# A change to a kernel

A Trainium2 kernel in raw Bass. Each change is traced through the code before it is run; then its result is given, and at the end why.

## The inputs

From the reference program:

~~~python
D_MODEL = 1024
BATCH = 1
SEQ = 512
DEPTH = 1
D_MIX = 2 * D_MODEL
D_POOL = D_MIX // 2
D_MLSTM = D_MIX - D_POOL
POOL_WINDOWS = (2, 4, 8, 16)
N_POOL_GROUPS = len(POOL_WINDOWS)
POOL_GROUP_DIM = D_POOL // N_POOL_GROUPS
N_HEADS = 4
HEAD_DIM = D_MLSTM // N_HEADS
QKV_BLOCK = 4
N_QKV_BLOCKS = D_MLSTM // QKV_BLOCK
CONV_WIDTH = 5
CHUNK = 128
N_DIRS = 2
EPS = 1e-6
NEG_INF = -1e30
DEPTH_2 = 2
N_MIXERS = 2
HEAD_DIM_2 = 64
ROPE_THETA = 10000.0
NORM_EPS = 1e-6
NSA_HEADS = 16
NSA_KV_HEADS = 4
CMP_LEN = 32
CMP_STRIDE = 16
CMP_HIDDEN = 256
SLC_LEN = 64
SLC_TOPK = 16
WIN_LEN = 512
FORCE_BONUS = 1e4
SLC_Q_CHUNK = 16
NSA_IN_DIM = NSA_HEADS * HEAD_DIM_2 + 6 * NSA_KV_HEADS * HEAD_DIM_2 + 3 * NSA_HEADS
SWA_HEADS = 16
SWA_KV_HEADS = 2
SWA_WINDOW = 128
SWA_IN_DIM = SWA_HEADS * HEAD_DIM_2 + 2 * SWA_KV_HEADS * HEAD_DIM_2
Q_BLOCK = 128
D_FF = 2816
CONV_WIDTH_2 = 3
N_A = (DEPTH_2 + 1) // 2
N_B = DEPTH_2 // 2
_drawn_inputs = setup_inputs
def setup_inputs(seed=0):
    out = dict(first_inputs(seed))
    for name, value in second_inputs(seed + 1).items():
        if name != "x":
            out[name + "_2"] = value
    return out
def setup_inputs(seed=0):
    import zlib
    import numpy as np
    out = dict(_drawn_inputs(seed))
    spreads = {}
    factors = {'conv_b': 3.187,
     'nsa_cmp_pe_2': 6.799,
     'nsa_gate_b_2': 3.787,
     'swa_b_qkv_2': 2.982,
     'swa_sinks_2': 59.28,
     'swa_b_o_2': 23.921,
     'ffn_conv_b_2': 3.977,
     'norm_mix_2': 6.056,
     'norm_ffn_2': 2.712,
     'norm_final_2': 7.768}
    for name, (base, spread) in spreads.items():
        noise = np.random.default_rng([zlib.crc32(name.encode()), seed]).standard_normal(out[name].shape)
        drawn = base * np.exp(spread * noise) if base else spread * noise
        out[name] = __import__('jax').numpy.asarray(drawn.astype(out[name].dtype))
    for name, factor in factors.items():
        out[name] = (out[name] * factor).astype(out[name].dtype)
    return out
~~~

## The kernel

This version passes the check below. Parts that the changes do not touch are left out, as marked.

~~~python
from contextlib import ExitStack
import numpy as np
import concourse.bass as bass
from concourse import mybir
F32 = mybir.dt.float32
F32R = mybir.dt.float32r
BF16 = mybir.dt.bfloat16
ALU = mybir.AluOpType
ACT = mybir.ActivationFunctionType
AX = mybir.AxisListType
P = 128
S = 512
NT = S // P
D = 1024
KT = D // P
# ... lines 16 to 23 left out
DH = 64
# ... lines 25 to 28 left out
FF = 2816
FT = FF // P
FTAPS = 3
RAW = 4
SPL = 2
# ... lines 34 to 36 left out
W0, T0, _w, _t = {}, {}, 0, 0
for _name, _n in STAGES:
    W0[_name], T0[_name] = _w, _t
# ... lines 40 to 59 left out
LAST_TILE = {"wo_pool": KT - 1, "wo_m": KT - 1, "nsa_o": KT - 1, "gu0": 2 * FT - 1, "swa_o": KT - 1, "gu1": 2 * FT - 1}
GATED = ["nsa", "gu0", "swa", "gu1"]
LOW_LAST = [("in", 31)] + [(stage, 1) for stage in GATED] + [("wo_m", 2), ("nsa_o", 2), ("swa", 2), ("swa_o", 2)]
LEFT = [4, 5, 6, 7, 2, 3, 0, 1]
def x_left(stage, k):
    return (KT - 1) * EDGES.index(stage) + k + 1
def last_in_bank(bank, stage, n):
    return max((T0[stage] + j for j in range(n) if BANK[T0[stage] + j] == bank), default=-1)
XST = [("in", 8), ("wo_pool", 8), ("wo_m", 8), ("nsa", 8), ("gu0", 8), ("down0", FT),
       ("swa", 8), ("gu1", 8), ("down1", FT)]
X0, _x = {}, 0
for _name, _n in XST:
    X0[_name] = _x
    _x += _n
COLS, _c = {}, 0
for _name, _n in [("g_in", 8), ("g_out", 8), ("pool_scale", 8), ("conv_w", 40), ("conv_b", 8), ("mh", 8),
                  ("skip", 8), ("b_gates", 1), ("g_mix0", 8), ("g_mix1", 8), ("g_ffn0", 8), ("g_ffn1", 8),
                  ("g_fin", 8), ("b_q", 8), ("b_k", 1), ("b_v", 1), ("b_o", 8), ("fcw0", 3 * FT), ("fcw1", 3 * FT),
                  ("fcb0", FT), ("fcb1", FT), ("pe_k", 32), ("pe_v", 32)]:
# ... lines 79 to 81 left out
NROW = 64
LOW_PARTS = [7, 8, 9, 10]
MERGED = {"nsa_o": 3 * KT, "swa_o": NT * KT + 3 * KT}
MERGED_PARTS = {"nsa_o": (6, 7), "swa_o": (0, 6)}
TURNED = [6, 7, 4, 5, 0, 1, 6, 7]
# ... lines 87 to 92 stand in the diff
def key_tiles(i, swa):
    return range(max(i - 1, 0), i + 1) if swa else range(i + 1)
OUT_DVE = 6
class Steps:
    def __init__(self, eng, sem):
# ... lines 98 to 102 left out
    def wait(self, n=None):
        self.eng.wait_ge(self.sem, self.off + (self.n if n is None else n))
def build(nc, a):
    with ExitStack() as ctx:
        def sb(name, shape, dt=F32):
            return ctx.enter_context(nc.sbuf_tensor("sb_" + name, shape, dt))
        def sem(name):
            return ctx.enter_context(nc.semaphore(name))
        R = sb("resid", [P, KT, S])
        XH = sb("x_hi", [P, KT, S], F32R)
        XL = sb("x_lo", [P, KT, S], F32R)
        raw = sb("raw", [P, RAW, KT, P])
        WH = sb("w_hi", [P, SPL, KT, P], F32R)
        WL = sb("w_lo", [P, SPL, KT, P], F32R)
# ... lines 117 to 119 left out
        ones = sb("ones", [P, P])
# ... lines 121 to 123 left out
        rstd = sb("rstd", [P, S])
        small = sb("small", [P, 160])
        PS = ctx.enter_context(nc.psum_tensor("ps", [P, 8, S], F32))
# ... lines 127 to 129 left out
        def rounded(scope, *parts):
            out, at = [], 0
            for name, start, shape in (*parts, ("end", NA, ())):
                if start > at:
                    scope.enter_context(nc.sbuf_tensor(f"sb_up_to_{parts[0][0]}_{name}", [P, start - at], F32))
# ... lines 135 to 147 left out
        def col(name, k=0):
            return cols[:, COLS[name] + k:COLS[name] + k + 1]
# ... lines 150 to 180 left out
        ACOL = carve(o_nm + S, 8, DH)
# ... lines 182 to 189 left out
        SQ, RMS = carve(0, 2, S), carve(1024, S)
# ... lines 191 to 216 left out
        SX = [carve(o1 + 8192 + 512 * i, HQ, CP) for i in range(2)]
        PTC = [carve(o1 + 10240 + 512 * i, 4, P) for i in range(2)]
        assert o2 + 4416 <= NA
        MID = carve(o, FT, S)
        AP_ = carve(o + 11264, 2, S + 2)
# ... lines 222 to 228 stand in the diff
            own, after = (H_R[:, :, HD * n:HD * (n + 1)] for n in (h, min(h + 1, HEADS - 1)))
            return part(C, h), own, after if h < HEADS - 1 else part(K1_R, 0)
        def map_parts(h):
            n = KEPT[h]
            return K1[:, 2 * h:2 * h + 2], K1_R[:, 2 * n:2 * n + 2], K1_R[:, 2 * h:2 * h + 2]
# ... lines 234 to 240 left out
        eps, warm = small[:, 120:121], small[:, 121:122]
        tok_std, tok_rstd = small[:, 0:4], small[:, 4:8]
# ... lines 243 to 256 left out
        tile_split = sem("tile_split")
        tile_used = sem("tile_used")
        freed = sem("freed")
        xh_ready, xl_ready = sem("xh_ready"), sem("xl_ready")
        x_free = sem("x_free")
        sq_ready, sq_acc, sq_sum, std_ready = sem("sq_ready"), sem("sq_acc"), sem("sq_sum"), sem("std_ready")
        gains_ready, ms_ready = sem("gains_ready"), sem("ms_ready")
        rstd_ready = sem("rstd_ready")
# ... lines 265 to 267 left out
        gained = sem("gained")
        out_d, out_p = sem("out_d"), sem("out_p")
        down_added = sem("down_added")
# ... lines 271 to 304 left out
        ff_conv, ff_silu, mid_ready, down_mm = sem("ff_conv"), sem("ff_silu"), sem("mid_ready"), sem("down_mm")
        out_done = sem("out_done")
        rstd_spread, rstd_copied, sq_pairs = sem("rstd_spread"), sem("rstd_copied"), sem("sq_pairs")
        block = ctx.enter_context(nc.Block())
        def psum(bank, n=S):
            return PS[:, bank, 0:n]
        def xst(name):
            return X0[name]
        @block.sync
        def _(sp):
            def constants():
                for dst, name in ((wqkv, "wqkv"), (bdm, "bdm"), (poolw, "pool_w"),
# ... lines 317 to 319 left out
                    sp.dma_start(dst, a[name]).then_inc(consts_in, 16)
            sp.dma_start(R[:, 0, :], a["x"][:, 0, :]).then_inc(x_in[0], 16)
            sp.dma_start(raw[:, 0], a["w"][stored(0)]).then_inc(raw_in[0], 16)
            for k in (2, 4, 6, 7):
                sp.dma_start(R[:, k, :], a["x"][:, k, :]).then_inc(x_in[k], 16)
            sp.dma_start(raw[:, 1], a["w"][stored(1)]).then_inc(raw_in[1], 16)
            sp.dma_start(cols[:, KT:], a["cols"][:, KT:]).then_inc(cols_in, 16)
            for w in range(2, RAW):
                sp.dma_start(raw[:, w], a["w"][stored(w)]).then_inc(raw_in[w], 16)
            sp.wait_ge(zero_set, 3)
            constants()
            for w in range(RAW, NW):
                if w == RAW:
                    sp.wait_ge(w0_lo, 2)
# ... lines 334 to 343 stand in the diff
            nc.gpsimd.memset(eps, EPS).then_inc(zero_set, 1)
            nc.gpsimd.memset(place_w, 0.0).then_inc(zero_set, 1)
            step = Steps(pool, o_step)
            def attention_out(stage, units, v0, swa):
                def weight(v):
# ... lines 349 to 355 left out
                    spread = lambda x: x.unsqueeze(3).broadcast_to([P, 2, pairs, DH])
                    inv = spread(tot[:, v % 2, :, 0:pairs])
# ... lines 358 to 362 left out
                    nc.gpsimd.tensor_tensor(out, inv, spread(g), ALU.mult).then_inc(w_ready, 1)
# ... lines 364 to 366 left out
                pool.wait_ge(tile_used, W0[stage])
                if not swa:
                    pool.wait_ge(cs_out, 2 * NT)
                for u in range(groups):
# ... lines 371 to 400 left out
                    if swa and u in LOW_PARTS:
# ... lines 402 to 407 left out
                        if part == len(LOW_PARTS) - 1:
                            ins.then_inc(tile_split, 1)
# ... lines 410 to 421 left out
            for w in range(1, NW):
# ... lines 423 to 437 left out
                for stage in GATED:
                    if w == W0[stage] + 1:
                        pool.wait_ge(xl_ready, X0[stage] + KT)
                if w == 1:
                    pool.wait_ge(xl_ready, KT)
                if w == W0["wo_m"] + 1:
                    pool.wait_ge(xl_ready, X0["wo_m"] + KT)
                if w == W0["nsa"] + 2:
                    pool.wait_ge(sq_acc, 7 * 3)
# ... lines 447 to 449 left out
                if w == GATES:
                    nc.gpsimd.tensor_tensor(WH[:, w % SPL, :, DH:DH + 3 * HQ], raw[:, w % RAW, :, 0:3 * HQ],
                                            WH[:, w % SPL, :, 0:3 * HQ].bitcast(F32), ALU.subtract).then_inc(tile_split, 1)
                    continue
                nc.gpsimd.tensor_tensor(WL[:, w % SPL], raw[:, w % RAW], WH[:, w % SPL].bitcast(F32), ALU.subtract
# ... lines 455 to 467 stand in the diff
            act.dma_start(cols[:, 0:KT], a["cols"][:, 0:KT]).then_inc(gain_in, 16)
            for k in (1, 3, 5):
                act.dma_start(R[:, k, :], a["x"][:, k, :]).then_inc(x_in[k], 16)
            act.wait_ge(zero_set, 3)
            nc.scalar.copy(warm, eps)
            def high(w):
# ... lines 474 to 476 left out
                if w >= SPL:
                    act.wait_ge(tile_used, w - SPL + 1)
                nc.scalar.copy(WH[:, w % SPL], raw[:, w % RAW]).then_inc(hi_made, 1)
            def square(q, k, ready=None):
                if ready:
                    act.wait_ge(*ready(k))
                if k == 0 and q:
                    act.wait_ge(rstd_ready, q)
                if k >= 3:
                    act.wait_ge(sq_acc, 7 * q + k - 2)
                nc.scalar.activation(SQ[:, k % 2] if k else RMS, R[:, k], ACT.Square).then_inc(sq_ready, 1)
            def times_gain(ready, gain, behind=None, order=range(KT)):
                for n, k in enumerate(order):
                    if behind and k < KT - 1:
                        act.wait_ge(x_free, x_left(behind, k))
                    act.wait_ge(*ready(n))
                    nc.scalar.mul(XH[:, k], R[:, k], col(gain, k)).then_inc(xh_ready, 1)
            def root(q, bank=7):
                nc.scalar.activation(warm, eps, ACT.Sqrt)
                act.wait_ge(sq_sum, q + 1)
                nc.scalar.activation(RMS, psum(bank), ACT.Sqrt, scale=1.0 / D, bias=eps).then_inc(std_ready, 1)
            act.wait_ge(gain_in, 16)
            for k in range(KT):
                act.wait_ge(x_in[k], 16)
                nc.scalar.mul(XH[:, k], R[:, k], col("g_in", k)).then_inc(xh_ready, 1)
                if k == 0:
                    act.wait_ge(raw_in[0], 16)
                    nc.scalar.copy(WH[:, 0, KT // 2:], raw[:, 0, KT // 2:]).then_inc(w0_rest, 1)
# ... lines 505 to 513 left out
            for j in range(1, 32):
                if j == 27:
                    act.wait_ge(pooled_ready, KT)
                    nc.scalar.copy(POOLW_R[:, 1], poolw).then_inc(poolw_hi, 1)
                if j == 31:
                    act.wait_ge(x_low_done, 1)
                    for k in range(KT):
                        nc.scalar.copy(XL[:, k], pooled[:, k]).then_inc(pooled_hi, 1)
                if 3 <= j < 31:
                    high(j + 2)
                if j in (11, 13):
                    n = (j - 11) // 2
                    act.wait_ge(qk_mm, n + 1)
                    nc.scalar.copy(QK[:, 4 * n:4 * n + 4].rearrange("p k a b -> p (k a b)"), psum(7)).then_inc(qk_out, 1)
# ... lines 528 to 538 left out
            act.wait_ge(tile_used, W0["wo_pool"])
            for k in range(KT):
                act.wait_ge(yp_ready, k + 1)
                nc.scalar.copy(XH[:, k], SZ[:, k]).then_inc(xh_ready, 1)
# ... lines 543 to 571 left out
            def decay(h, j):
                act.wait_ge(wd_ready, 2 * (h + 1))
                for d in range(2):
# ... lines 575 to 577 left out
                    bias = ACOL[:, j, 32 * d + h:32 * d + h + 1]
# ... lines 579 to 659 left out
            def compressed_tokens(tokens):
                for n in tokens:
                    for hh in range(2):
# ... lines 663 to 665 left out
                        nc.scalar.activation(out[:, hh, :, 0:CMP], tok[:, :, n % 16, n // 16:n // 16 + CMP], ACT.Identity,
                                             bias=cols[half, COLS["pe_v"] + n:COLS["pe_v"] + n + 1]).then_inc(xv_ready, 1)
# ... lines 668 to 728 left out
            def attention(units, v0, swa, last_query=None):
                def exps(v):
# ... lines 731 to 734 left out
                    for hh in range(2):
                        act.wait_ge(nmax, 2 * v + hh + 1)
                        for r in range(pairs):
                            ins = nc.scalar.activation(PE_[:, v % 2, hh, n * r:n * (r + 1)],
                                                       PS[:, 2 + 2 * (v % 2) + hh, n * r:n * (r + 1)], ACT.Exp, scale=-1.0,
                                                       bias=nmr[:, v % 4, hh, r:r + 1],
# ... lines 741 to 756 left out
                last = v0 + len(units)
# ... lines 758 to 781 left out
            def ffn(layer, q):
                w0, wd = W0[f"gu{layer}"], W0[f"down{layer}"]
# ... lines 784 to 787 left out
                def silu(f):
                    act.wait_ge(ff_conv, layer * FT + f + 1)
                    nc.scalar.activation(SA[:, f % 2], CV[:, f % 2], ACT.Silu).then_inc(ff_silu, 1)
                high(w0 + 3)
                def hidden_high(f):
                    act.wait_ge(mid_ready, layer * FT + f + 1)
                    nc.scalar.copy(XH[:, f % 4], MID[:, f]).then_inc(xh_ready, 1)
                for f in range(1, FT):
                    high(w0 + 2 * f + 2)
                    if f == FT - 1:
                        for n in range(4):
                            act.wait_ge(x_free, x_left(f"gu{layer}", n))
# ... lines 800 to 804 left out
                for f in range(FT):
                    if f < FT - 1:
                        high(wd + f + 2)
                    if f == 6 and layer == 0:
                        act.wait_ge(xl_ready, X0["down0"] + 4)
                        for dst, name in ((cs, "cos"), (sn, "sin")):
                            act.dma_start(dst, a[name]).then_inc(consts_in, 16)
                    if f + 4 < FT:
                        act.wait_ge(tile_used, wd + f + 1)
# ... lines 814 to 826 left out
            nc.scalar.activation(warm, eps, ACT.Sqrt)
            high(W0["swa"] + 4)
            act.wait_ge(sq_sum, 4 + 1)
            nc.scalar.activation(RMS, psum(7), ACT.Sqrt, scale=1.0 / D, bias=eps).then_inc(std_ready, 1)
            def add_bias(j):
                if j in (0, 9):
                    act.wait_ge(freed, T0["swa"] + j + 1)
                    b, bias = TB[:, j // 9], col("b_v") if j == 0 else b_last
                else:
                    act.wait_ge(q_scaled, j)
                    b, bias = psum(BANK[T0["swa"] + j]), col("b_k") if j == 1 else col("b_q", j - 2)
                nc.scalar.activation(b, b, ACT.Identity, bias=bias).then_inc(qb_ready, 1)
# ... lines 839 to 846 left out
            nc.scalar.copy(VS[:, :, 0:2, 0:DH], values).then_inc(tok_out, 1)
            act.wait_ge(sink_ready, 1)
            nc.scalar.activation(VW[:, :, 0:2, 0:DH], values, ACT.Copy, scale=but_first).then_inc(tok_out, 1)
# ... lines 850 to 854 left out
                if v == 0:
                    add_bias(9)
                else:
                    high(W0["swa"] + 11)
            attention(SWA_UNITS, len(NSA_UNITS), True, last_query)
# ... lines 860 to 882 stand in the diff
            def split_rest(x, gain, order=range(KT), at=0):
                for n, k in enumerate(order):
                    dve.wait_ge(xh_ready, X0[x] + at + n + 1)
                    nc.vector.scalar_tensor_tensor(XL[:, k], R[:, k], col(gain, k), XH[:, k].bitcast(F32),
                                                   ALU.mult, ALU.subtract).then_inc(xl_ready, 1)
            def add_square(q, k):
                dve.wait_ge(sq_ready, 8 * q + k + 1)
                if 7 * q + k > 1:
                    dve.wait_ge(sq_acc, 7 * q + k - 1)
                nc.vector.tensor_tensor(RMS, RMS, SQ[:, k % 2], ALU.add).then_inc(sq_acc, 1)
            def add_two_squares(k):
                for n, total in enumerate((RMS, rstd[:])):
                    dve.wait_ge(sq_ready, 8 + 2 * k + n + 1)
                    dve.wait_ge(sq_acc, 7 + max(2 * (k - 2) + n + 1, 0))
                    nc.vector.tensor_tensor(total, total, SQ[:, n], ALU.add).then_inc(sq_acc, 1)
            def inverse(q, out):
                dve.wait_ge(std_ready, q + 1)
                nc.vector.reciprocal(out, RMS).then_inc(rstd_ready, 1)
                dve.wait_ge(rstd_ready, q + 1)
            def product(stage, j):
                dve.wait_ge(tile_used, W0[stage] + j + 1)
                return BANK[T0[stage] + j]
            def lo(stage, k, src):
                dve.wait_ge(xh_ready, X0[stage] + k + 1)
                nc.vector.tensor_tensor(XL[:, k], src, XH[:, k].bitcast(F32), ALU.subtract).then_inc(xl_ready, 1)
            def add_residual(stage, bias=None, tiles=range(KT), behind=None):
                for k in tiles:
                    b = product(stage, k)
                    if bias:
                        ins = nc.vector.scalar_tensor_tensor(R[:, k], psum(b), col(bias, k), R[:, k], ALU.add, ALU.add)
                    else:
                        ins = nc.vector.tensor_tensor(R[:, k], psum(b), R[:, k], ALU.add)
# ... lines 915 to 917 left out
            def norm_tile(k, gain, by):
                nc.vector.scalar_tensor_tensor(R[:, k], R[:, k], col(gain, k), by, ALU.mult, ALU.mult).then_inc(normed, 1)
            dve.wait_ge(raw_in[0], 16)
            halves = (slice(0, KT // 2), slice(KT // 2, KT))
            nc.vector.tensor_copy(WH[:, 0, halves[0]], raw[:, 0, halves[0]]).then_inc(w0_hi, 1)
            dve.wait_ge(gain_in, 16)
            for ks, made in zip(halves, (w0_hi, w0_rest)):
                dve.wait_ge(made, 1)
                nc.vector.tensor_tensor(WL[:, 0, ks], raw[:, 0, ks], WH[:, 0, ks].bitcast(F32), ALU.subtract).then_inc(w0_lo, 1)
# ... lines 927 to 955 left out
            def conv_tile(p, j):
                b = product("in", p)
                nc.vector.tensor_tensor(U[:, j, UPAD:UPAD + S], psum(b), rstd[:], ALU.mult).then_inc(freed, 1)
# ... lines 959 to 1300 left out
            def attention(units, v0, swa, queries=None):
# ... lines 1302 to 1342 left out
                last = v0 + len(units)
# ... lines 1344 to 1367 left out
            def masks_and_sinks():
                step.mark(nc.vector.tensor_scalar(but_first, ident[:, 0:1], -1.0, 1.0, ALU.mult, ALU.add))
                step.mark(nc.vector.tensor_copy(banded[:, 1:P], masks[:, 2, 1:]))
                step.mark(nc.vector.tensor_copy(banded[:, P:2 * P], masks[:, 1]))
                step.mark(nc.vector.memset(banded[:, 0:1], 0.0))
                left, (rest0, rest1) = rows[:, 48:64], (sink_rest[:, 0], sink_rest[:, 1])
                step.mark(nc.vector.memset(oneb[:], 1.0))
                step.mark(nc.vector.tensor_tensor(sink_at, ident[:, 0:3], ident[:, DH:DH + 3], ALU.add))
                for n, rest in enumerate((rest0, rest1, None)):
                    step.mark(nc.vector.tensor_copy(sink_parts[:, n], left))
                    step.wait()
                    if rest is not None:
                        step.mark(nc.vector.tensor_tensor(rest, left, sink_parts[:, n], ALU.subtract))
                        step.wait()
                        left = rest
                step.mark(nc.vector.tensor_scalar(sink_rows[:], sink_parts[:, 0], sink_at[:, 0:1], None, ALU.mult))
                step.wait()
                step.mark(nc.vector.scalar_tensor_tensor(sink_rows[:], sink_parts[:, 1], sink_at[:, 1:2], sink_rows[:], ALU.mult, ALU.add))
                step.wait()
                nc.vector.scalar_tensor_tensor(sink_rows[:], sink_parts[:, 2], sink_at[:, 2:3], sink_rows[:], ALU.mult, ALU.add
                                               ).then_inc(sink_ready, 1)
            def ffn(layer):
                st, t0 = f"gu{layer}", T0[f"gu{layer}"]
                fcw = cols[:, COLS[f"fcw{layer}"]:COLS[f"fcw{layer}"] + 3 * FT]
                fcb = cols[:, COLS[f"fcb{layer}"]:COLS[f"fcb{layer}"] + FT]
                step.mark(nc.vector.memset(AP_[:, :, 0:2], 0.0))
                step.wait()
                def rest(f):
                    dve.wait_ge(xh_ready, X0[f"down{layer}"] + f + 1)
                    nc.vector.tensor_tensor(XL[:, f % 4], MID[:, f], XH[:, f % 4].bitcast(F32), ALU.subtract).then_inc(xl_ready, 1)
                def hidden(f):
                    b = f % 2
                    w = [fcw[:, t * FT + f:t * FT + f + 1] for t in range(3)]
                    bias = fcb[:, f:f + 1]
                    bank = product(st, 2 * f)
                    nc.vector.tensor_tensor(AP_[:, b, 2:2 + S], psum(bank), rstd[:], ALU.mult).then_inc(freed, 1)
                    dve.wait_ge(freed, t0 + 2 * f + 1)
                    step.mark(nc.vector.tensor_scalar(CV[:, b], AP_[:, b, 0:S], w[0], bias, ALU.mult, ALU.add))
                    step.wait()
                    step.mark(nc.vector.scalar_tensor_tensor(CV[:, b], AP_[:, b, 1:1 + S], w[1], CV[:, b], ALU.mult, ALU.add))
                    step.wait()
                    nc.vector.scalar_tensor_tensor(CV[:, b], AP_[:, b, 2:2 + S], w[2], CV[:, b], ALU.mult, ALU.add
                                                   ).then_inc(ff_conv, 1)
                    if f == FT - 1:
                        rest(0)
                    bank = product(st, 2 * f + 1)
                    nc.vector.tensor_tensor(TU[:, b], psum(bank), rstd[:], ALU.mult).then_inc(freed, 1)
                    dve.wait_ge(freed, t0 + 2 * f + 2)
                    dve.wait_ge(ff_silu, layer * FT + f + 1)
                    nc.vector.tensor_tensor(MID[:, f], TU[:, b], SA[:, b], ALU.mult).then_inc(mid_ready, 1)
                for f in range(FT):
                    hidden(f)
                for f in range(1, 4):
                    rest(f)
# ... lines 1422 to 1429 stand in the diff
                    else:
                        dve.wait_ge(tile_used, W0[f"down{layer}"] + FT)
                    nc.vector.tensor_tensor(R[:, k], psum(k), R[:, k], ALU.add).then_inc(down_added, 1)
            attention(NSA_UNITS, 0, False)
            dve.wait_ge(merged, NT * KT)
# ... lines 1435 to 1443 left out
            inverse(3, rstd[:])
            ffn(0)
            split_rest("swa", "g_mix1", LEFT)
            for k in range(1, KT):
                add_square(4, k)
            inverse(4, rstd[:])
            dve.wait_ge(consts_in, 16 * 20)
            t0 = T0["swa"]
            def scaled(j):
                b = product("swa", j)
                if j == 0:
                    dve.wait_ge(freed, t0)
                    nc.vector.tensor_tensor(TB[:, 0], psum(b), rstd[:], ALU.mult).then_inc(freed, 1)
                elif j == 9:
                    dve.wait_ge(freed, t0 + 9)
                    nc.vector.scalar_tensor_tensor(TB[:, 1], psum(b), float(DH) ** -0.5, rstd[:], ALU.mult, ALU.mult).then_inc(freed, 1)
                else:
                    nc.vector.tensor_tensor(psum(b), psum(b), rstd[:], ALU.mult).then_inc(q_scaled, 1)
# ... lines 1462 to 1473 left out
            step.mark(nc.vector.tensor_scalar(b_last, col("b_q", 7), float(DH) ** -0.5, None, ALU.mult))
# ... lines 1475 to 1481 left out
            add_residual("swa_o", "b_o", tiles=range(KT - 1), behind=lambda k: k and add_square(5, k))
            split_rest("gu1", "g_ffn1", range(5))
            add_residual("swa_o", "b_o", tiles=[KT - 1])
            split_rest("gu1", "g_ffn1", range(5, KT), 5)
            add_square(5, KT - 2)
# ... lines 1487 to 1502 stand in the diff
            def norm(q):
                pe.wait_ge(sq_acc, 7 * (q + 1))
                if q == 0:
                    pe.wait_ge(zero_set, 2)
                mm(psum(7), ones[:], RMS, start=True, stop=True).then_inc(sq_sum, 1)
            def two_norms():
                pe.wait_ge(sq_acc, 7 * 3)
                mm(psum(7), ones[:], RMS, start=True, stop=True).then_inc(sq_sum, 1)
                mm(psum(6), ones[:], rstd[:], start=True, stop=True).then_inc(sq_sum, 1)
# ... lines 1512 to 1514 left out
            def channel_major(stage, j, n):
                w, t = W0[stage] + j, T0[stage] + j
                wait_bank(t)
                pe.wait_ge(*((hi_made, w) if (stage, j) in LOW_LAST else (tile_split, w)))
                s = w % SPL
                order = LEFT if stage == "swa" else range(KT)
                if j == 0 and stage != "in" and stage not in MERGED:
                    for n_, k in enumerate(order):
                        pe.wait_ge(xh_ready, X0[stage] + n_ + 1)
                        mm(psum(BANK[t]), WH[:, s, k], XH[:, k], start=(n_ == 0), stop=False)
                        mm(psum(BANK[t]), WL[:, s, k], XH[:, k], start=False, stop=False)
                    for n_, k in enumerate(order):
                        pe.wait_ge(xl_ready, X0[stage] + n_ + 1)
                        ins = mm(psum(BANK[t]), WH[:, s, k], XL[:, k], start=False, stop=(n_ == KT - 1))
                    ins.then_inc(tile_used, 1)
                    return
                if w == GATES:
                    for x in (XH, XL):
                        for k in range(KT):
                            ins = mm(psum(BANK[t]), WH[:, s, k], x[:, k], start=(x is XH and k == 0), stop=(x is XL and k == KT - 1))
                    ins.then_inc(tile_used, 1)
                    return
                if (stage, j) in LOW_LAST:
                    for x in (XH, XL):
# ... lines 1539 to 1542 left out
                    pe.wait_ge(tile_split, w)
                    for k in range(KT):
                        ins = mm(psum(BANK[t]), WL[:, s, k], XH[:, k], start=False, stop=(k == KT - 1))
                    ins.then_inc(tile_used, 1)
                    return
                for k in range(KT):
                    if j == 0:
                        pe.wait_ge(xh_ready, X0[stage] + k + 1)
                        pe.wait_ge(xl_ready, X0[stage] + k + 1)
# ... lines 1552 to 1557 left out
                ins.then_inc(tile_used, 1)
            def first_tile():
                out = psum(BANK[0])
                def high(k):
                    pe.wait_ge(*((w0_hi, 1) if k < KT // 2 else (w0_rest, 1)))
                    pe.wait_ge(xh_ready, k + 1)
# ... lines 1564 to 1567 left out
                def rest(k):
                    pe.wait_ge(xl_ready, k + 1)
# ... lines 1570 to 1928 left out
            def attention(stage, units, v0, swa, lead=None, last_tile=None):
# ... lines 1930 to 1995 left out
                def output(v, turned):
# ... lines 1997 to 1999 left out
                    if not turned:
                        turn_weight(v, slice(0, P)).then_inc(w_half, 1)
# ... lines 2002 to 2012 left out
                last = v0 + len(units)
# ... lines 2014 to 2025 left out
                for v in range(v0, last):
                    if v + 2 == last and not swa:
                        pe.wait_ge(p_exp, 2 * (last - 1))
# ... lines 2029 to 2032 left out
                    if v + 1 < last:
                        turn(v + 1, None if first else v)
                    if v + 3 < last:
# ... lines 2036 to 2038 left out
                    if not first:
                        output(v, v + 1 < last)
# ... lines 2041 to 2043 left out
                merged_part(stage, 0, range(most, KT))
                merged_part(stage, 1, range(3, KT))
            def ffn(layer, q):
                st, sd = f"gu{layer}", f"down{layer}"
                w0, t0, x0 = W0[st], T0[st], X0[st]
# ... lines 2049 to 2055 stand in the diff
                    if f == 0:
                        for k in order:
                            if last_in_bank(k, st, 2 * FT) >= 0:
                                pe.wait_ge(freed, last_in_bank(k, st, 2 * FT) + 1)
                            mm(psum(k), WH[:, s, k], XH[:, x], start=True, stop=False)
                            mm(psum(k), WL[:, s, k], XH[:, x], start=False, stop=False)
                        pe.wait_ge(xl_ready, xd + 1)
                        for k in order:
                            ins = mm(psum(k), WH[:, s, k], XL[:, x], start=False, stop=False)
# ... lines 2065 to 2075 stand in the diff
            attention("nsa_o", NSA_UNITS, 0, False, last_chunk)
            pe.wait_ge(o_done, len(NSA_UNITS))
            linear("nsa_o", first=2)
            ffn(0, 3)
            pe.wait_ge(down_added, 2)
            first_two("swa")
            pe.wait_ge(down_added, KT)
            linear("swa", 9, 4, first=2)
            attention("swa_o", SWA_UNITS, len(NSA_UNITS), True, None, lambda: channel_major("swa", 9, 10))
# ... lines 2085 to 2102 stand in the diff
def _vec(v):
    return v.reshape(-1, P).T
_QUADS = [np.arange(16 * q, 16 * q + 16) for q in range(2)]
PERM = np.concatenate([np.concatenate([x, x + 32]) for x in _QUADS])
def _constants():
# ... lines 2108 to 2205 left out
~~~

## The check

Each version is built for the chip and then run in the instruction-level simulator with its race detector on. The run must end, and the outputs must be finite and agree with the reference within bounds. A version can fail by a data race, a semaphore race, a deadlock, NaN or inf, wrong values, a read of memory that it has not written, or a refusal by the build. The simulator fills memory that was never written with NaN and refuses most reads of bytes that still belong to an earlier tile.

## Change 1, to the kernel above

~~~diff
--- before.py
+++ after.py
@@ -87,6 +87,7 @@
 NSA_UNITS = [(c, 1 if i >= 2 else 2, m, i) for i in range(NT) for c in range(0, 8, 1 if i >= 2 else 2) for m in range(2)]
 SWA_UNITS = [(c, 2, 0, i) for cs_, is_ in (((0, 2, 4), (1, 2, 0)), ((6,), (0, 1, 2)), ((0, 2, 4, 6), (3,))) for i in is_ for c in cs_]
 KEPT = {1: 0, 2: 1, 3: 1}
+SIDES = (slice(0, S // 2), slice(S // 2, S))
 HALVES = (slice(0, P // 2), slice(P // 2, P))
 def score_columns(i, swa):
     return P * len(key_tiles(i, swa)) + (1 if swa and i == 0 else 0)
@@ -222,7 +223,7 @@
         CV = carve(o + 12292, 2, S)
         SA = carve(o + 13316, 2, S)
         TU = carve(o + 14340, 2, S)
-        SQ6 = [CV[:, 0], CV[:, 1], SA[:, 0], SA[:, 1]]
+        SQ8 = [CV[:, 0], CV[:, 1], SA[:, 0], SA[:, 1], RMS, SQ[:, 1], SQ[:, 0], TU[:, 0]]
         TB = KW
         def score_parts(h):
             part = lambda x, n: x[:, 2 * n:2 * n + 2].rearrange("p e (a b) -> p (e a) b", b=HD)
@@ -334,10 +335,13 @@
                 else:
                     sp.wait_ge(tile_split, w - RAW)
                 sp.dma_start(raw[:, w % RAW], a["w"][stored(w)]).then_inc(raw_in[w % RAW], 16)
+            for k in range(KT):
+                sp.wait_ge(out_d, k + 1)
+                sp.dma_start(a["out"][:, k, SIDES[0]], R[:, k, SIDES[0]]).then_inc(out_done, 16)
             for k in range(OUT_DVE):
-                sp.wait_ge(out_d, k + 1)
-                sp.dma_start(a["out"][:, k, :], R[:, k, :]).then_inc(out_done, 16)
-            sp.wait_ge(out_done, 16 * KT)
+                sp.wait_ge(out_d, KT + k + 1)
+                sp.dma_start(a["out"][:, k, SIDES[1]], R[:, k, SIDES[1]]).then_inc(out_done, 16)
+            sp.wait_ge(out_done, 16 * 2 * KT)
         @block.gpsimd
         def _(pool):
             nc.gpsimd.memset(ones[:], 1.0).then_inc(zero_set, 1)
@@ -455,13 +459,19 @@
                                         ).then_inc(tile_split, 1)
                 if w == W0["wo_m"]:
                     gated(range(2, 6))
-            for n in (0, 2):
-                pool.wait_ge(sq_ready, 8 * 6 + n + 2)
-                nc.gpsimd.tensor_tensor(SQ6[n], SQ6[n], SQ6[n + 1], ALU.add).then_inc(sq_pairs, 1)
+            for n, m in ((0, 1), (2, 3), (4, 5), (6, 7), (0, 2), (4, 6)):
+                if m == n + 1:
+                    pool.wait_ge(sq_ready, 8 * 6 + m + 1)
+                else:
+                    pool.wait_ge(sq_pairs, m // 2 + 1)
+                nc.gpsimd.tensor_tensor(SQ8[n][:, SIDES[0]], SQ8[n][:, SIDES[0]], SQ8[m][:, SIDES[0]], ALU.add).then_inc(sq_pairs, 1)
+            for n in (0, 2, 4):
+                pool.wait_ge(sq_ready, 8 * 7 + n + 2)
+                nc.gpsimd.tensor_tensor(SQ8[n][:, SIDES[1]], SQ8[n][:, SIDES[1]], SQ8[n + 1][:, SIDES[1]], ALU.add).then_inc(sq_pairs, 1)
             pool.wait_ge(rstd_copied, 1)
             for n, k in enumerate(range(OUT_DVE, KT)):
                 pool.wait_ge(gained, n + 1)
-                nc.gpsimd.tensor_tensor(R[:, k], R[:, k], rstd[:], ALU.mult).then_inc(out_p, 1)
+                nc.gpsimd.tensor_tensor(R[:, k, SIDES[1]], R[:, k, SIDES[1]], rstd[:, SIDES[1]], ALU.mult).then_inc(out_p, 1)
         @block.scalar
         def _(act):
             step = Steps(act, act_step)
@@ -860,23 +870,26 @@
             residual_squares("swa_o", 5)
             times_gain(lambda k: (freed, T0["swa_o"] + k + 1), "g_ffn1", "swa_o")
             ffn(1, 5)
-            for n, k in enumerate(LEFT):
-                act.wait_ge(down_added, KT + n + 1)
-                if n == 7:
-                    act.wait_ge(sq_acc, 7 * 6 + 1)
-                nc.scalar.activation(SQ6[n] if n < 4 else RMS if n == 4 else SQ[:, n % 2], R[:, k], ACT.Square
-                                     ).then_inc(sq_ready, 1)
+            def last_root(side):
+                act.wait_ge(sq_sum, 7 + side)
+                nc.scalar.activation(tok_std[:, 2 * side:2 * side + 2], PS[:, 4 + 2 * side:6 + 2 * side, 0], ACT.Sqrt,
+                                     scale=1.0 / D, bias=eps).then_inc(std_ready, 1)
             nc.scalar.activation(warm, eps, ACT.Sqrt)
-            act.wait_ge(sq_sum, 7)
-            nc.scalar.activation(tok_std, PS[:, 4:8, 0], ACT.Sqrt, scale=1.0 / D, bias=eps).then_inc(std_ready, 1)
-            act.wait_ge(sq_ready, 8 * 7)
+            for side, cols_ in enumerate(SIDES):
+                for n, k in enumerate(LEFT):
+                    act.wait_ge(down_added, KT * (side + 2) + n + 1)
+                    nc.scalar.activation(SQ8[n][:, cols_], R[:, k, cols_], ACT.Square).then_inc(sq_ready, 1)
+                    if side and n == 4:
+                        last_root(0)
+            last_root(1)
+            act.wait_ge(sq_ready, 8 * 8)
             for k in range(OUT_DVE, KT):
-                nc.scalar.mul(R[:, k], R[:, k], col("g_fin", k)).then_inc(gained, 1)
-            act.wait_ge(rstd_spread, 2)
-            nc.scalar.copy(rstd[:], psum(3)).then_inc(rstd_copied, 1)
+                nc.scalar.mul(R[:, k, SIDES[1]], R[:, k, SIDES[1]], col("g_fin", k)).then_inc(gained, 1)
+            act.wait_ge(rstd_spread, 3)
+            nc.scalar.copy(rstd[:, SIDES[1]], PS[:, 3, SIDES[1]]).then_inc(rstd_copied, 1)
             for k in range(OUT_DVE, KT):
                 act.wait_ge(out_p, k - OUT_DVE + 1)
-                act.dma_start(a["out"][:, k, :], R[:, k, :]).then_inc(out_done, 16)
+                act.dma_start(a["out"][:, k, SIDES[1]], R[:, k, SIDES[1]]).then_inc(out_done, 16)
         @block.vector
         def _(dve):
             step = Steps(dve, dve_step)
@@ -1422,8 +1435,9 @@
                 for f in range(FT):
                     if f + 4 < FT:
                         rest(f + 4)
-                if layer == 0:
-                    masks_and_sinks()
+                if layer:
+                    return
+                masks_and_sinks()
                 for n, k in enumerate(LEFT):
                     if n < KT - 1:
                         dve.wait_ge(down_mm, (KT - 1) * layer + n + 1)
@@ -1487,16 +1501,30 @@
             add_square(5, KT - 1)
             inverse(5, rstd[:])
             ffn(1)
-            for k in range(5, KT):
-                dve.wait_ge(sq_ready, 8 * 6 + k + 1)
-                dve.wait_ge(sq_acc, 7 * 6 + k - 5)
-                nc.vector.tensor_tensor(RMS, RMS, SQ[:, k % 2], ALU.add).then_inc(sq_acc, 1)
-            dve.wait_ge(std_ready, 7)
-            nc.vector.reciprocal(tok_rstd, tok_std).then_inc(rstd_ready, 1)
+            def last_inverse(side):
+                dve.wait_ge(std_ready, 7 + side)
+                nc.vector.reciprocal(tok_rstd[:, 2 * side:2 * side + 2], tok_std[:, 2 * side:2 * side + 2]).then_inc(rstd_ready, 1)
+            for n, k in enumerate(LEFT):
+                dve.wait_ge(*((down_mm, KT - 1 + n + 1) if n < KT - 1 else (tile_used, W0["down1"] + FT - 2)))
+                nc.vector.tensor_tensor(R[:, k], psum(k), R[:, k], ALU.add).then_inc(down_added, 1)
+            for side, cols_ in enumerate(SIDES):
+                for n, k in enumerate(LEFT):
+                    dve.wait_ge(down_mm, 2 * (KT - 1) + KT * side + n + 1)
+                    nc.vector.tensor_tensor(R[:, k, cols_], PS[:, k, cols_], R[:, k, cols_], ALU.add).then_inc(down_added, 1)
+                    if side and n == 5:
+                        last_inverse(0)
             dve.wait_ge(sq_ready, 8 * 7)
             dve.wait_ge(rstd_spread, 1)
+            for k in range(KT):
+                nc.vector.scalar_tensor_tensor(R[:, k, SIDES[0]], R[:, k, SIDES[0]], col("g_fin", k), PS[:, 4, SIDES[0]],
+                                               ALU.mult, ALU.mult).then_inc(out_d, 1)
+                if k == 5:
+                    last_inverse(1)
+            dve.wait_ge(sq_ready, 8 * 8)
+            dve.wait_ge(rstd_spread, 2)
             for k in range(OUT_DVE):
-                nc.vector.scalar_tensor_tensor(R[:, k], R[:, k], col("g_fin", k), psum(2), ALU.mult, ALU.mult).then_inc(out_d, 1)
+                nc.vector.scalar_tensor_tensor(R[:, k, SIDES[1]], R[:, k, SIDES[1]], col("g_fin", k), PS[:, 2, SIDES[1]],
+                                               ALU.mult, ALU.mult).then_inc(out_d, 1)
         @block.tensor
         def _(pe):
             mm = nc.tensor.matmul
@@ -2049,7 +2077,7 @@
                 wd, xd = W0[sd], X0[sd]
                 linear(st, 2 * FT, q)
                 order = sorted(range(KT), key=lambda k: last_in_bank(k, st, 2 * FT))
-                for f in range(FT):
+                for f in range(FT - 2 if layer else FT):
                     s, x = (wd + f) % SPL, f % 4
                     pe.wait_ge(tile_split, wd + f)
                     pe.wait_ge(xh_ready, xd + f + 1)
@@ -2065,11 +2093,12 @@
                         ins.then_inc(tile_used, 1)
                         continue
                     pe.wait_ge(xl_ready, xd + f + 1)
-                    for n, k in enumerate(LEFT if f == FT - 1 else range(KT)):
+                    last = FT - 3 if layer else FT - 1
+                    for n, k in enumerate(LEFT if f == last else range(KT)):
                         mm(psum(k), WH[:, s, k], XH[:, x], start=False, stop=False)
                         mm(psum(k), WH[:, s, k], XL[:, x], start=False, stop=False)
-                        ins = mm(psum(k), WL[:, s, k], XH[:, x], start=False, stop=(f == FT - 1))
-                        if f == FT - 1 and n < KT - 1:
+                        ins = mm(psum(k), WL[:, s, k], XH[:, x], start=False, stop=(f == last))
+                        if f == last and n < KT - 1:
                             ins.then_inc(down_mm, 1)
                     ins.then_inc(tile_used, 1)
             pe.wait_ge(cs_arg, NT)
@@ -2085,18 +2114,45 @@
             pe.wait_ge(o_done, len(NSA_UNITS) + len(SWA_UNITS))
             linear("swa_o", first=2)
             ffn(1, 5)
-            pe.wait_ge(down_added, KT + 4)
-            for n, squares in enumerate((SQ6[0], SQ6[2], RMS)):
-                pe.wait_ge(*((sq_pairs, n + 1) if n < 2 else (sq_acc, 7 * 6 + 3)))
-                for i in range(NT):
-                    ins = mm(PS[:, 4 + i, 0:1], squares[:, P * i:P * (i + 1)], ones[:, 0:1], start=(n == 0), stop=(n == 2))
-            ins.then_inc(sq_sum, 1)
-            pe.wait_ge(rstd_ready, 7)
-            pe.wait_ge(down_added, 2 * KT)
-            for bank in (2, 3):
-                for i in range(NT):
+            def token_sums(side):
+                lists = [(SQ8[0], sq_pairs, 5), (SQ8[4], sq_pairs, 6)] if side == 0 else [
+                    (SQ8[0], sq_pairs, 7), (SQ8[2], sq_pairs, 8), (SQ8[4], sq_pairs, 9), (SQ8[6], sq_ready, 8 * 7 + 7),
+                    (SQ8[7], sq_ready, 8 * 8)]
+                for n, (squares, ready, value) in enumerate(lists):
+                    pe.wait_ge(ready, value)
+                    for i in range(2 * side, 2 * side + 2):
+                        ins = mm(PS[:, 4 + i, 0:1], squares[:, P * i:P * (i + 1)], ones[:, 0:1], start=(n == 0), stop=(n == len(lists) - 1))
+                ins.then_inc(sq_sum, 1)
+            def spread(side, bank):
+                pe.wait_ge(rstd_ready, 7 + side)
+                for i in range(2 * side, 2 * side + 2):
                     ins = nc.tensor.transpose(PS[:, bank, P * i:P * (i + 1)], tok_rstd[:, i:i + 1].broadcast_to([P, P]), ident[:])
                 ins.then_inc(rstd_spread, 1)
+            wd, xd = W0["down1"], X0["down1"]
+            for f in (FT - 2, FT - 1):
+                pe.wait_ge(tile_split, wd + f)
+                pe.wait_ge(xh_ready, xd + f + 1)
+                pe.wait_ge(xl_ready, xd + f + 1)
+            for side, cols_ in enumerate(SIDES):
+                for n, k in enumerate(LEFT):
+                    pe.wait_ge(down_added, KT * (side + 1) + n + 1)
+                    out = PS[:, k, cols_]
+                    for f in (FT - 2, FT - 1):
+                        s, x = (wd + f) % SPL, f % 4
+                        mm(out, WH[:, s, k], XH[:, x, cols_], start=(f == FT - 2), stop=False)
+                        mm(out, WH[:, s, k], XL[:, x, cols_], start=False, stop=False)
+                        ins = mm(out, WL[:, s, k], XH[:, x, cols_], start=False, stop=(f == FT - 1))
+                    ins.then_inc(down_mm, 1)
+                    if side and n == 4:
+                        pe.wait_ge(down_added, 3 * KT + 2)
+                        token_sums(0)
+                    if side and n == 6:
+                        spread(0, 4)
+            pe.wait_ge(down_added, 3 * KT + 4)
+            token_sums(1)
+            pe.wait_ge(down_added, 4 * KT)
+            spread(1, 2)
+            spread(1, 3)
 def _tiles(w):
     k, m = w.shape
     return np.ascontiguousarray(w.reshape(KT, P, m // P, P).transpose(2, 1, 0, 3))
~~~

### Trace

1. Hunks in order.
- `SIDES`: columns 0:256 and 256:512.
- `SQ8` replaces `SQ6`: CV0, CV1, SA0, SA1, RMS, SQ1, SQ0, TU0.
- SP: 8 side-0 and 6 side-1 stores; `out_d`, `out_done`.
- Pool: nine pair adds on `sq_pairs`; `rstd` multiply on side 1.
- ACT: squares per side, `last_root`, `gained`, copy of bank 3 after `rstd_spread` 3.
- DVE `ffn`: early return for layer 1.
- DVE tail: 8 whole and 16 half adds, `last_inverse`, outputs from banks 4 and 2.
- PE `ffn`: layer 1 stops at f = 19.
- PE tail: f = 20, 21 per side, `token_sums`, `spread`.

2. Counts (KT = 8, FT = 22, LEFT = 4,5,6,7,2,3,0,1).
- `down_mm`: layer 0 gives 1..7, f = 19 of layer 1 gives 8..14, side 0 gives 15..22, side 1 gives 23..30. DVE waits `KT - 1 + n + 1` = 8..14, then 14 + 8·side + n + 1. They match.
- `down_added`: layer 0 gives 1..8, whole adds 9..16, side 0 17..24, side 1 25..32. ACT waits 17..24 and 25..32.
- `sq_ready`: 48 before, 49..56, then 57..64.
- `sq_sum`, `std_ready`, `rstd_ready`: the old tail waited for 7 on each, so 6 stand before, and the sides give 7 and 8.
- `out_done`: 8 + 6 + 2 = 16 DMAs = `16 * 2 * KT`. `out_d` reaches 14, and SP's last wait is 8 + 5 + 1 = 14.

3. Is a removed `tile_used` increment needed? Tile w brings it to w + 1, so f = 19 gives `W0["down1"]` + 20, which is DVE's wait at n = 7. The values +21 and +22 are gone. `high(wd + f + 2)` waits wd + f + 1; at f = 19 that is wd + 20. At f = 20 the tile would be wd + 22, past the stage. The lines of `high` that treat that index are left out. The printed wait `wd + f + 1` under `f + 4 < FT` stops at wd + 18. No printed wait starves.

4. Operands of the PE tail. Slots (wd+20)%2 and (wd+21)%2 differ, x = 0 and 1, and all three ready semaphores are waited for both f. down1 is the last stage in `XST`, and the printed writers of XH and XL stop at f = 21.

5. Half-bank accumulation. The Trainium skill, "PSUM — Partial Sum Buffer", states that a first matmul clears the written-bits of the whole bank but not data, and that two engines on one bank and quadrant collide even on disjoint columns.
- Side 0, trip n: PE waits 9 + n, the whole add of bank k. Trip 0: bank 4, wait 9. Trip 7: bank 1, wait 16.
- Side 1, trip n: PE waits 17 + n, DVE's side-0 read of that bank.
- Each group of six matmuls closes before another start reaches its bank. DVE reads after `down_mm`.

6. `token_sums(0)` writes column 0 of banks 4 and 5 after side 1, n = 4, behind `down_added` 26, the side-1 reads of banks 4 and 5. ACT's `last_root(0)` reads them after `sq_sum` 7. DVE's remaining adds are on banks 6, 7, 2, 3, 0, 1, so no bank is shared.

7. `spread(0, 4)` overwrites bank 4, columns 0:256. Is ACT's read finished? `rstd_ready` 7 follows `std_ready` 7, which that activation raises. DVE reads bank 4 after `rstd_spread` 1, and no later PE write targets bank 4.

8. `token_sums(1)` writes banks 6 and 7 behind `down_added` 28, the adds n = 2, 3. `spread(1, 2)` and `spread(1, 3)` wait for 32 and `rstd_ready` 8. DVE reads bank 2 at `rstd_spread` 2 while PE writes bank 3; ACT reads bank 3 at 3. The banks are distinct.

9. Cycle search through the interleaving.
- PE side 1, n = 4 needs `sq_pairs` 6, from `sq_ready` 56, from `down_added` 24: all behind it.
- ACT n = 4 needs `down_added` 29, from `down_mm` 27, raised before `token_sums(0)`; then `sq_sum` 7 arrives.
- DVE n = 5 needs `down_mm` 28, issued after `token_sums(0)`; `last_inverse(0)` then finds `std_ready` 7.
- PE n = 6 raises 29, then waits for `rstd_ready` 7, which needs only 28. n = 7 raises 30.
- `token_sums(1)` needs `sq_ready` 64 from `down_added` 32, from `down_mm` 30. `last_inverse(1)` at k = 5 needs `sq_sum` 8, which does not depend on `out_d`.
No cycle forms.

10. Pool chains. `sq_pairs` 1..4 are the pairs, with waits 50, 52, 54, 56. Add (0,2) waits 2, covering both inputs. Add (4,6) waits 4, covering SQ8[4] at 3 and SQ8[6] at 4. The Trainium skill, "GPSIMD Engine Reference", warns that consecutive Pool instructions are no barrier; both dependent adds carry a semaphore wait. Side 1 waits 58, 60, 62 and gives 7, 8, 9. PE reads SQ8[6] at 63 and SQ8[7] at 64. Side 0 sums 0..3 and 4..7; side 1 covers all eight.

11. Old users of the square buffers. RMS: `inverse(5)` precedes DVE's adds and waits for its own `rstd_ready`. TU0: last read by `MID[:, 20]`; `rest(20)` waits `xh_ready`, raised after `mid_ready`, before DVE raises 17. SQ0 and SQ1: `add_square(5, 6)` and `(5, 7)` feed `sq_acc` 42, then norm, root and `inverse(5)`. The removed `sq_acc` waits guarded only reuse of SQ slots, and each half is now written once. The lines placing SQ among scoped tensors (`rounded`) are left out; RMS, SQ0 and SQ1 were already written in this tail.

12. Same-engine hazards on R. The Trainium skill, "VectorE: DVE Perf Modes", says a same-engine read after write needs a semaphore. The side-0 add reads what the whole add wrote: whole add raises 9 + n, PE waits for it and raises 15 + n, DVE waits for that. Side 1 is later in the same chain. The side-0 outputs wait `sq_ready` 56, after all adds and squares of that half. The side-1 outputs wait 64, as does ACT before the `g_fin` multiply. Pool waits `gained` and `rstd_copied`. SP stores of side 0 touch bytes disjoint from side-1 writes.

13. `small`: the roots write `tok_std` 0:2 and 2:4, the inverses write `tok_rstd` likewise, and each `spread` reads only its own two columns. Each DVE op has at most one PSUM tensor input, Pool touches no PSUM, half rows are 1 KiB contiguous, and nothing new is allocated.

14. Values: the whole add brings f = 0..19, the half adds f = 20, 21. Every output half gets gain times its own tokens' `rstd`; bank 4 columns 0:256 hold tokens 0..255.

15. Weighing. No printed line leaves a race, a starved wait or an unwritten read. The riskiest new access is PE restarting a bank whose other half DVE reads, closed by `pe.wait_ge(down_added, KT * (side + 1) + n + 1)`. The residual doubt is an unseen wait on the dropped `tile_used` values. The forecast is a pass.

Verdict before the run: it passes the check (chance of passing: 80 in 100).

### Result

The version passed the check. It also gave the right result on a Trainium2 chip.

## Why change 1 passed

A near version failed with a data race:

~~~text
PsumBankConflict: PSUM bank conflict (core 0): PE WRITE(ps) and the earlier DVE READ(ps) both use PSUM bank 4, partitions 0-31, and nothing orders them: the earlier instruction is DVE instruction #1557 and engine PE is only synchronized with DVE instructions through #1556.
Prior Instruction I-7017 : DVE TensorTensor wait:S[down_mm]>=8 out=[dt.float32@sb_resid_set+2048:[[4096, 128], [1, 256]]] in=[dt.float32@ps_set+2048:[[4096, 128], [1, 256]], dt.float32@sb_resid_set+2048:[[4096, 128], [1, 256]]] op=AluOpType.add  update:S[down_added]++1
[cut]
~~~

From that version to this one (the hunks that bear on the fault; one other is left out):

~~~diff
--- before.py
+++ after.py
@@ -1505,14 +1505,17 @@
                 dve.wait_ge(std_ready, 7 + side)
                 nc.vector.reciprocal(tok_rstd[:, 2 * side:2 * side + 2], tok_std[:, 2 * side:2 * side + 2]).then_inc(rstd_ready, 1)
+            for n, k in enumerate(LEFT):
+                dve.wait_ge(*((down_mm, KT - 1 + n + 1) if n < KT - 1 else (tile_used, W0["down1"] + FT - 2)))
+                nc.vector.tensor_tensor(R[:, k], psum(k), R[:, k], ALU.add).then_inc(down_added, 1)
             for side, cols_ in enumerate(SIDES):
                 for n, k in enumerate(LEFT):
-                    dve.wait_ge(down_mm, KT - 1 + KT * side + n + 1)
+                    dve.wait_ge(down_mm, 2 * (KT - 1) + KT * side + n + 1)
                     nc.vector.tensor_tensor(R[:, k, cols_], PS[:, k, cols_], R[:, k, cols_], ALU.add).then_inc(down_added, 1)
-                    if side and n == 3:
+                    if side and n == 5:
                         last_inverse(0)
             dve.wait_ge(sq_ready, 8 * 7)
             dve.wait_ge(rstd_spread, 1)
             for k in range(KT):
-                nc.vector.scalar_tensor_tensor(R[:, k, SIDES[0]], R[:, k, SIDES[0]], col("g_fin", k), PS[:, 2, SIDES[0]],
+                nc.vector.scalar_tensor_tensor(R[:, k, SIDES[0]], R[:, k, SIDES[0]], col("g_fin", k), PS[:, 4, SIDES[0]],
                                                ALU.mult, ALU.mult).then_inc(out_d, 1)
                 if k == 5:
@@ -2091,9 +2094,10 @@
                         continue
                     pe.wait_ge(xl_ready, xd + f + 1)
-                    for n, k in enumerate(LEFT if f == FT - 1 else range(KT)):
+                    last = FT - 3 if layer else FT - 1
+                    for n, k in enumerate(LEFT if f == last else range(KT)):
                         mm(psum(k), WH[:, s, k], XH[:, x], start=False, stop=False)
                         mm(psum(k), WH[:, s, k], XL[:, x], start=False, stop=False)
-                        ins = mm(psum(k), WL[:, s, k], XH[:, x], start=False, stop=(f == FT - 1))
-                        if f == FT - 1 and n < KT - 1:
+                        ins = mm(psum(k), WL[:, s, k], XH[:, x], start=False, stop=(f == last))
+                        if f == last and n < KT - 1:
                             ins.then_inc(down_mm, 1)
                     ins.then_inc(tile_used, 1)
@@ -2126,24 +2130,26 @@
                 ins.then_inc(rstd_spread, 1)
             wd, xd = W0["down1"], X0["down1"]
+            for f in (FT - 2, FT - 1):
+                pe.wait_ge(tile_split, wd + f)
+                pe.wait_ge(xh_ready, xd + f + 1)
+                pe.wait_ge(xl_ready, xd + f + 1)
             for side, cols_ in enumerate(SIDES):
-                for f in (FT - 2, FT - 1):
-                    s, x = (wd + f) % SPL, f % 4
-                    pe.wait_ge(tile_split, wd + f)
-                    pe.wait_ge(xh_ready, xd + f + 1)
-                    pe.wait_ge(xl_ready, xd + f + 1)
-                    for n, k in enumerate(LEFT):
-                        out = PS[:, k, cols_]
-                        mm(out, WH[:, s, k], XH[:, x, cols_], start=False, stop=False)
+                for n, k in enumerate(LEFT):
+                    pe.wait_ge(down_added, KT * (side + 1) + n + 1)
+                    out = PS[:, k, cols_]
+                    for f in (FT - 2, FT - 1):
+                        s, x = (wd + f) % SPL, f % 4
+                        mm(out, WH[:, s, k], XH[:, x, cols_], start=(f == FT - 2), stop=False)
                         mm(out, WH[:, s, k], XL[:, x, cols_], start=False, stop=False)
                         ins = mm(out, WL[:, s, k], XH[:, x, cols_], start=False, stop=(f == FT - 1))
-                        if f == FT - 1:
-                            ins.then_inc(down_mm, 1)
-                        if side and f == FT - 1 and n == 1:
-                            pe.wait_ge(down_added, 2 * KT)
-                            token_sums(0)
-                        if side and f == FT - 1 and n == 6:
-                            spread(0, 2)
+                    ins.then_inc(down_mm, 1)
+                    if side and n == 4:
+                        pe.wait_ge(down_added, 3 * KT + 2)
+                        token_sums(0)
+                    if side and n == 6:
+                        spread(0, 4)
+            pe.wait_ge(down_added, 3 * KT + 4)
             token_sums(1)
-            pe.wait_ge(down_added, 3 * KT)
+            pe.wait_ge(down_added, 4 * KT)
             spread(1, 2)
             spread(1, 3)
~~~

The weakest place is the PE tail, which writes both column halves of each PSUM bank while DVE reads them. The deciding rule is the one cited in step 5: two engines on one bank and quadrant collide even on disjoint columns. The message applies the same rule.

In the near version DVE's I-7017 waits `down_mm>=8` and reads bank 4, columns 0:256. PE went on to side 1 and wrote bank 4 before any wait for that read; its wait `down_added` 16 stands only after n = 1 of f = 21. The PE instruction is cut from the message. The printed PE writes to bank 4 between `down_mm` 8 and that wait are the f = 20 and f = 21 matmuls into `PS[:, 4, SIDES[1]]`.

This version puts `pe.wait_ge(down_added, KT * (side + 1) + n + 1)` before each bank's group. Side 0 waits 9..16, the new whole-bank adds, and side 1 waits 17..24, DVE's side-0 reads.

`start=(f == FT - 2)` clears the written-bits of the whole bank. No partial sum is lost, because the group closes at `last = FT - 3` and `nc.vector.tensor_tensor(R[:, k], psum(k), R[:, k], ALU.add)` moves f = 0..19 into R first.

The other new PSUM writers are ordered too. `token_sums(0)` waits 26 (banks 4, 5), `token_sums(1)` waits 28 (banks 6, 7), and the spreads into banks 2 and 3 wait 32. `spread(0, 4)` follows ACT's root through `std_ready` 7 and `rstd_ready` 7.

The trace in hindsight. Step 5 decided it, and step 15 named the wait whose absence broke the near version.

Step 11 is false in "guarded only reuse of SQ slots". Only ACT's wait at `n == 7` did that. DVE's `sq_acc` waits 42..44 ordered the running sum in RMS, and PE's wait 45 ordered its read. They left together with that sum, so no harm followed. Step 11's "each half is now written once" holds for ACT only: Pool's pair adds write `SQ8[n]` again, behind `sq_ready` and `sq_pairs`.

Step 3's "No printed wait starves" rested on left-out lines: at f = 20, `high(wd + 22)` would ask `tile_used` wd + 21, which is no longer raised. Step 11 rested on left-out lines for `rounded` and for the `hidden_high` call that `rest(20)` waits on. The pass settles these doubts.

To carry over. When a PSUM bank is split into column halves so that evacuation overlaps matmuls, check that every PE write to the bank waits for the last engine read of that bank, whichever half it read. Check also that a new `start=True` comes only after the other half's group has closed, and, if more is still to be added to that half's partial sum, only after it has been moved out.
